# A change to a kernel

A Trainium2 kernel in Tile. Each change is traced through the code before it is run; then its result is given, and at the end why.

## The inputs

From the reference program:

~~~python
D_MODEL = 1024
BATCH = 1
SEQ = 256
DEPTH = 1
HEAD_DIM = 64
ROPE_DIM = HEAD_DIM // 4
ROPE_THETA = 500000.0
DIFF_HEADS = 4
DIFF_V_DIM = 2 * HEAD_DIM
NSA_HEADS = 8
NSA_KV_HEADS = 2
NSA_GROUP = NSA_HEADS // NSA_KV_HEADS
N_BRANCH = 3
CMP_BLOCK = 32
CMP_STRIDE = 16
CMP_HIDDEN = 4 * HEAD_DIM
SEL_BLOCK = 64
SEL_TOP_N = 16
WINDOW = 512
D_FF = 2816
Q_BLOCK = 128
SEL_Q_CHUNK = 64
MIX_WIDTH = DIFF_HEADS * DIFF_V_DIM + NSA_HEADS * HEAD_DIM
IN_SIZES = (DIFF_HEADS * 2 * HEAD_DIM, DIFF_HEADS * 2 * HEAD_DIM, DIFF_HEADS * DIFF_V_DIM,
            NSA_HEADS * HEAD_DIM) + (NSA_KV_HEADS * HEAD_DIM,) * 6 + (NSA_HEADS * N_BRANCH,)
IN_WIDTH = sum(IN_SIZES)
EPS = 1e-6
NEG_INF = -1e30
FORCE_SCORE = 1e9
DEPTH_2 = 2
ATTN_HEADS = 16
ATTN_KV_HEADS = 4
ATTN_GROUP = ATTN_HEADS // ATTN_KV_HEADS
ATTN_HEAD_DIM = 64
ATTN_Q_DIM = ATTN_HEADS * ATTN_HEAD_DIM
ATTN_KV_DIM = ATTN_KV_HEADS * ATTN_HEAD_DIM
ATTN_IN_DIM = ATTN_Q_DIM + 2 * ATTN_KV_DIM
WINDOW_2 = 128
def setup_inputs(seed=0):
    out = dict(first_inputs(seed))
    for name, value in second_inputs(seed + 1).items():
        if name != "x":
            out[name + "_2"] = value
    return out
def setup_inputs(seed=0):
    import zlib
    import numpy as np
    out = dict(_drawn_inputs(seed))
    spreads = {}
    factors = {'lambda_k1': 8.0,
     'lambda_q2': 8.0,
     'cmp_pe_k': 8.0,
     'attn_q_gain_2': 7.648,
     'attn_k_gain_2': 8.0,
     'gdn_norm_2': 3.486,
     'ffn_conv_b_2': 5.572,
     'attn_sinks_2': 8.0}
    for name, (base, spread) in spreads.items():
        noise = np.random.default_rng([zlib.crc32(name.encode()), seed]).standard_normal(out[name].shape)
        drawn = base * np.exp(spread * noise) if base else spread * noise
        out[name] = jnp.asarray(drawn.astype(out[name].dtype))
    for name, factor in factors.items():
        out[name] = (out[name] * factor).astype(out[name].dtype)
    return out
~~~

## The kernel

This version passes the check below. Parts that the changes do not touch are left out, as marked.

~~~python
import numpy as np
from contextlib import ExitStack, nullcontext
import concourse.bass as bass
import concourse.tile as tile
from concourse import mybir
from concourse._compat import with_exitstack
F32 = mybir.dt.float32
BF16 = mybir.dt.bfloat16
F32R = mybir.dt.float32r
I32 = mybir.dt.int32
AF = mybir.ActivationFunctionType
OP = mybir.AluOpType
AX = mybir.AxisListType
PSUM = bass.MemoryType.PSUM
DRAM = bass.MemoryType.DRAM
LAG = 5
NRAW = 3
NBIG = 12
U = 1.3
LEAD = 8
ALT = 'tr', 'lin', 'xn'
CMP = 15.0, 3.0, 0.8
W2K = dict(ws=(4, 4), wp=(2, 2), wt=(2, 1), wa=(2, 1))
NORM = 8.0
EPS = 1e-6
HALVES = slice(0, 64), slice(64, 128)
DEC = "c0", 2.0
CHAIN = 0.85
FILL = "z1", "v0", "kq1", "oa", "z2", "v1", "z3"
ENG = dict(z1=2, v0=3, oa=3, z2=2, z3=2, v1=3)
PRI = dict()
MP = 0, 1
MAGIC = 1597463007.0
BIG = 1e30
INV_FREQ = [1.0, 0.1939227432012558, 0.03760603070259094, 0.007292664609849453,
            0.0014142135623842478, 0.00027424818836152554, 5.3182957344688475e-05,
            1.0313385246263351e-05]
def split_bits(v, bits):
    m, e = np.frexp(v)
    hi = np.ldexp(np.round(m * 2.0 ** bits), int(e) - bits)
    return float(hi), v - hi
def host_consts():
    p = np.arange(128)
    cols, at = [], {}
    def put(name, a):
        a = np.asarray(a, np.float32).reshape(128, -1)
        at[name] = (sum(c.shape[1] for c in cols), a.shape[1])
        cols.append(a)
    put("idn", np.eye(128))
    causal = np.where(p[None, :] <= p[:, None], 0.0, -BIG)
    put("mask", np.concatenate([np.zeros((128, 128)), np.where(p[None, :] > p[:, None], 0.0, -BIG), causal], 1))
# ... lines 52 to 65 left out
    for b in (16,):
        s, d = p[:, None], p[None, :]
        m = (s // (2 * b) == d // (2 * b)) & (s // b % 2 == 0) & (d // b % 2 == 1)
        put(f"lv{b}", np.where(m, -1.0, 0.0) + np.eye(128))
    put("tri", (p[:, None] <= p[None, :]))
    y = np.arange(2)[None, :, None]
    s = np.arange(16)[None, None, :]
# ... lines 73 to 75 left out
    put("mb", np.where(p[:, None] // 16 == np.arange(8)[None, :], 0.5, 0.0))
    return np.ascontiguousarray(np.concatenate(cols, 1)), at
class Kern:
    def __init__(self, ctx, tc, ins, at, out):
        self.tc, self.nc, self.i, self.out = tc, tc.nc, ins, out
        nc = self.nc
        def pool(n, b, **k):
            return ctx.enter_context(tc.tile_pool(name=n, bufs=b, **k))
        self.per = pool("per", 1)
        self.raw = pool("raw", NRAW)
        self.wk = pool("wk", 2)
        self.k = self.flip = 0
        self.turns = {}
        self.alt = False
        self.sm = pool("sm", 2)
        self.big = pool("big", NBIG)
        self.ps = pool("ps", 2, space=PSUM)
        self.dr = pool("dr", 1, space=DRAM)
        self.units, self.gains, self.pend = {}, {}, set()
        self.ahead = LAG
        self.turn = 0
        self.x = [self.per.tile([128, 1024], F32, name=f"x{t}") for t in range(2)]
        for t in range(2):
            nc.sync.dma_start(self.x[t], ins["x"][0, t * 128:t * 128 + 128, :])
        cst = self.per.tile([128, ins["consts"].shape[1]], F32, name="cst")
        nc.sync.dma_start(cst, ins["consts"])
        self.c = {n: cst[:, o:o + w] for n, (o, w) in at.items()}
        self.idn = self.c["idn"]
        self.xTh = self.per.tile([128, 8, 256], F32R, name="xTh")
        self.xTl = self.per.tile([128, 8, 256], F32R, name="xTl")
        self.r = [None, None]
        self.junk = self.per.tile([128, 512], BF16, name="junk")
    def slot(self, name, dt=F32):
        t = self.big.tile([128, 2048], dt, name=name, tag="big")
        if name != "u":
            self.nc.gpsimd.memset(t[:, 0:1].bitcast(F32), 0.0)
        return t
    def work(self, tag, *sh):
        k = self.side(tag)
        t = self.wk.tile([128, 512], F32, name=f"{tag}{k}", bufs=W2K[tag][k])
        if not sh:
            return t
        pat = " ".join("abcd"[:len(sh)])
        n = int(np.prod(sh))
        return t[:, :n].rearrange(f"p ({pat}) -> p {pat}", **dict(zip("abcd", sh))) if len(sh) > 1 else t[:, :n]
    def small(self, name, n, bufs=1, dt=F32):
        sh = [128, n] if isinstance(n, int) else [128, *n]
        return self.sm.tile(sh, dt, name=f"{name}_{self.k}", bufs=bufs)
    def mid(self, name, n=1024, bufs=1, dt=F32):
        return self.wk.tile([128, n], dt, name=f"{name}_{self.side(name)}", bufs=bufs)
    def on(self, k, gen):
        while True:
            was, self.k = self.k, k
            r = next(gen, None)
            self.k = was
            if r is None:
                return
            yield r
    def side(self, tag):
        if tag not in ALT or not self.alt:
            return self.k
        self.turns[tag] = self.turns.get(tag, 1) ^ 1
        return self.turns[tag]
    def bank(self, tag, k=None):
        q = self.ps.tile([128, 512], F32, name=f"{tag}{self.side(tag)}", bufs=2)
        return q if k is None else q.rearrange("p (k n) -> p k n", k=k)
    def unit(self, W, k0, nk, c0, ncol, rows=None, shared=False, eng=None):
        key = (W.tensor.name, W.offset, k0, c0)
        if shared:
            self.pend ^= {key}
        if key in self.units:
            return self.units[key]
        nc = self.nc
        n = nk * ncol
        raw = self.raw.tile([128, 1024], F32, name="raw")
        def v(t):
            return t[:, :n].rearrange("p (k c) -> p k c", c=ncol)
        if rows is None:
            nc.sync.dma_start(v(raw), W[k0 * 128:(k0 + nk) * 128, c0:c0 + ncol]
                              .rearrange("(k p) c -> p k c", p=128))
        else:
            for j, r in enumerate(rows):
                nc.sync.dma_start(raw[j * 64:j * 64 + 64, :ncol], W[r:r + 64, c0:c0 + ncol])
        u = self.slot("u", F32R)
        hi, lo = u[:, :1024], u[:, 1024:]
        with self.sooner("u"):
            nc.scalar.copy(hi[:, :n], raw[:, :n])
            (eng or nc.vector.tensor_tensor)(lo[:, :n], raw[:, :n], hi[:, :n], op=OP.subtract)
        self.units[key] = (v(hi), v(lo))
        return self.units[key]
    def sooner(self, what):
        n = PRI.get(what, 0)
        return self.tc.high_priority(n) if n else nullcontext()
    def pick(self, what):
        n = ENG.get(what, 0)
        v, g = self.nc.vector.tensor_tensor, self.nc.gpsimd.tensor_tensor
        def sub(lo, raw, hi, op):
            self.turn += 1
            (g if n and self.turn % n == 0 else v)(lo, raw, hi, op=op)
        return sub
    def gain(self, g):
        key = (g.tensor.name, g.offset)
        if key not in self.gains:
            t = self.wk.tile([128, 1024], F32, name="gb")
            self.nc.sync.dma_start(t, g[None, :].to_broadcast([128, 1024]))
            self.gains[key] = t
        return self.gains[key]
    def bcast_load(self, pool, name, src, n):
        t = pool.tile([128, n], F32, name=name)
        self.nc.sync.dma_start(t, src[None, :].to_broadcast([128, n]))
        return t
    def split(self, hi, lo, src, col=None):
        if col is None:
            self.nc.scalar.copy(hi, src)
            self.nc.vector.tensor_tensor(lo, src, hi, op=OP.subtract)
        else:
            self.nc.scalar.activation(hi, src, AF.Copy, scale=col)
            self.nc.vector.scalar_tensor_tensor(lo, src, col, hi, op0=OP.mult, op1=OP.subtract)
    def mm3(self, out, xh, xl, wh, wl, first, last):
        mm = self.nc.tensor.matmul
        mm(out, xh, wh, start=first, stop=False)
        mm(out, xh, wl, start=False, stop=False)
        mm(out, xl, wh, start=False, stop=last)
    def rsqrt1(self, s, inv, post, keep):
        g = self.nc.gpsimd
        c = post / inv ** 0.5
        y = self.small(keep, 1, 2)
        h, p = (self.small(f"r{n}", 1) for n in "hp")
        g.tensor_scalar(y.bitcast(I32), s.bitcast(I32), -0.5, MAGIC + np.log2(c) * 2.0 ** 23,
                        op0=OP.mult, op1=OP.add)
        g.tensor_scalar(h, s, -0.5 / c ** 2, None, op0=OP.mult)
        for _ in range(3):
            g.tensor_scalar(p, y, y[:, 0:1], h[:, 0:1], op0=OP.mult, op1=OP.mult)
            g.tensor_scalar(y, p, 1.5, y[:, 0:1], op0=OP.add, op1=OP.mult)
        return y
    def rsqrtn(self, ss, inv, eps, keep=None):
        g = self.nc.gpsimd
        n = ss.shape[1]
        a, p = (self.small(f"r{k}{n}", n) for k in "ap")
        y = self.small(keep, n, 2) if keep else self.small(f"ry{n}", n)
# ... lines 216 to 224 left out
    def rsqrtv(self, ss, eps):
        v = self.nc.vector
        a, y, p = (self.small(f"v{k}", ss.shape[1]) for k in "ayp")
        v.tensor_scalar(a, ss, eps, None, op0=OP.add)
        v.tensor_scalar(y.bitcast(I32), a.bitcast(I32), -0.5, MAGIC, op0=OP.mult, op1=OP.add)
        for _ in range(3):
            v.scalar_tensor_tensor(p, y, -0.5, y, op0=OP.mult, op1=OP.mult)
            v.tensor_tensor(p, p, a, op=OP.mult)
            v.scalar_tensor_tensor(y, p, 1.5, y, op0=OP.add, op1=OP.mult)
        return y
    def row_rsqrt(self, src, post=1.0, keep="ry"):
        nc = self.nc
        ss = [self.small(f"ss{h}", 1) for h in range(2)]
        junk = self.junk
        for h in range(2):
            nc.scalar.activation(junk, src[h], AF.Square, accum_out=ss[h])
        s = self.small("ss", 1)
        nc.gpsimd.tensor_scalar(s, ss[0], ss[1][:, 0:1], EPS * 1024.0, op0=OP.add, op1=OP.add)
        return self.rsqrt1(s, 1.0 / 1024.0, post, keep)
    def prenorm(self, t, g, late):
        nc = self.nc
        x, gb = self.x[t], self.gain(g)
# ... lines 247 to 260 left out
    def transposes(self, srcs):
        p, n = srcs[0].shape
        q = self.bank("tr")
        v = q[:n, :len(srcs) * p].rearrange("n (k p) -> n k p", p=p)
        for j, s in enumerate(srcs):
            self.nc.tensor.transpose(v[:, j, :], s, self.idn[:p, :p])
        return v
    def post_norm(self, t, q, g, scale):
        nc = self.nc
        gb = self.gain(g)
        y = self.mid("xn")
        r = self.row_rsqrt(q, scale)
        sl = [slice(0, 512), slice(512, 1024)]
        for h in range(2):
            nc.vector.tensor_tensor(y[:, sl[h]], q[h], gb[:, sl[h]], op=OP.mult)
        for h in range(2):
            nc.vector.scalar_tensor_tensor(self.x[t][:, sl[h]], y[:, sl[h]], r[:, 0:1],
                                           self.x[t][:, sl[h]], op0=OP.mult, op1=OP.add)
    def residual(self, t, q):
        for h in range(2):
            self.residual_half(t, h, q[h])
    def residual_half(self, t, h, q):
        xs = self.x[t][:, h * 512:h * 512 + 512]
        self.nc.vector.tensor_tensor(xs, q, xs, op=OP.add)
    def linA(self, t, W, c0, ncol, evac, eng=None):
        q = self.bank("lin")
        nk = 2 if ncol > 128 else 8
        for k0 in range(0, 8, nk):
            wh, wl = self.unit(W, k0, nk, c0, ncol, shared=True, eng=eng)
            for k in range(nk):
                kk = k0 + k
# ... lines 292 to 297 left out
    def linK(self, t, W, kts, hh, hl, fin, rows=None, k_off=0, eng=None):
        q = [self.bank("lin") for _ in range(2)]
        for n, k in enumerate(kts):
            wh, wl = self.unit(W, k + k_off, 1, 0, 1024, rows(k) if rows else None, shared=True, eng=eng)
            xh, xl = (z[k // 8][:, k % 8, t * 128:t * 128 + 128] for z in (hh, hl))
            for h in range(2):
                s = slice(h * 512, h * 512 + 512)
                self.mm3(q[h], xh, xl, wh[:, 0, s], wl[:, 0, s], n == 0, n == len(kts) - 1)
            if n == len(kts) - 1:
                fin(t, q)
            yield U
    def linH(self, t, W, kts, hh, hl, fin, rows):
        us = []
        for h in range(2):
            q = self.bank("lin")
            for n, k in enumerate(kts):
                if h == 0:
                    us.append(self.unit(W, k, 1, 0, 1024, rows(k), shared=True))
                xh, xl = (z[0][:, k, t * 128:t * 128 + 128] for z in (hh, hl))
                s = slice(h * 512, h * 512 + 512)
# ... lines 318 to 321 left out
    def linB(self, W, ct, eng=None):
        v = self.bank("lin", 2)
        mm = self.nc.tensor.matmul
        for k0 in (0, 4):
            wh, wl = self.unit(W, k0, 4, ct * 128, 256, eng=eng)
            for j in range(2):
                for k in range(4):
# ... lines 329 to 336 left out
    def conv(self, acc, g, taps, bias):
        nc, n = self.nc, len(taps)
        if bias is None:
            nc.scalar.activation(acc, g, AF.Copy, scale=taps[-1])
        else:
            nc.scalar.activation(acc, g, AF.Identity, bias=bias, scale=taps[-1])
        for d in range(1, n):
            nc.vector.scalar_tensor_tensor(acc[:, d:], g[:, :256 - d], taps[n - 1 - d], acc[:, d:],
                                           op0=OP.mult, op1=OP.add)
    def columns(self, name, rows):
        n = sum(r.shape[0] for r in rows)
        a = self.work("wa", 128)
        o = 0
        for r in rows:
            self.nc.sync.dma_start(a[o:o + r.shape[0], :], r)
            o += r.shape[0]
        q = self.transposes([a[:n, :]])
        c = self.per.tile([128, n], F32, name=name)
        self.nc.scalar.copy(c, q[:, 0, :])
        return c
    def ffn_setup(self):
        i = self.i
        self.fcv = [self.columns(f"cv{l}", [i["ffn_conv_2"][l].rearrange("k (c p) -> (k c) p", p=128),
                                            i["ffn_conv_b_2"][l].rearrange("(c p) -> c p", p=128),
                                            i["gdn_norm_2"]])
                    for l in range(2)]
        self.gnc = self.fcv[0][:, 96:97]
    def glu_lead(self, t, st):
        if "uT" not in st:
            st["uT"] = self.slot("uT").rearrange("p (k n) -> p k n", k=8)
        for c0 in range(0, LEAD * 128, 512):
            def evac(q, c0=c0):
                tmp = self.work("wa")
                self.nc.scalar.activation(tmp, q, AF.Copy, scale=self.r[t][:, 0:1])
                p = self.transposes([tmp[:, j * 128:j * 128 + 128] for j in range(4)])
                self.nc.scalar.copy(st["uT"][:, c0 // 128:c0 // 128 + 4, t * 128:t * 128 + 128], p)
            yield from self.linA(t, st["Wu"], c0, 512, evac)
    def rms_row(self):
        nc = self.nc
        p = self.bank("tr")
        for t in range(2):
            d = self.work("wa", 128)
            nc.gpsimd.tensor_scalar(d, self.idn, self.r[t][:, 0:1], None, op0=OP.mult)
            nc.tensor.matmul(p[:, t * 128:t * 128 + 128], self.c["tri"][:, 127:128].to_broadcast([128, 128]), d,
                             start=True, stop=True)
        row = self.wk.tile([128, 256], F32, name="rrow", bufs=1)
        nc.scalar.copy(row, p[:, 0:256])
        return row[:, None, :].to_broadcast([128, 2, 256])
    def glu_both(self, st):
        nc = self.nc
        row = self.rms_row()
        hh, hl = st["hh"], st["hl"] = [], []
        setups = st.get("setups", [])
        for c in range(0, st["FF"] // 128, 2):
            if setups and c >= 4:
                setups.pop(0)()
            if c % 8 == 0:
                for z, n in ((hh, "hh"), (hl, "hl")):
                    z.append(self.slot(n, F32R).rearrange("p (k n) -> p k n", k=8))
            self.flip ^= 1
            self.k = self.flip
            g = self.linB(st["Wg"], c)
            sg = self.work("ws", 2, 256)
            if "conv" in st:
                cv = self.fcv[st["conv"]]
# ... lines 402 to 410 left out
            if c >= LEAD:
                nc.gpsimd.tensor_tensor(sg, sg, row, op=OP.mult)
            u = st["uT"][:, c:c + 2, :] if c < LEAD else self.linB(st["Wu"], c)
            h = self.work("wp", 2, 256)
            nc.vector.tensor_tensor(h, sg, u, op=OP.mult)
            self.split(*(z[c // 8][:, c % 8:c % 8 + 2, :] for z in (hh, hl)), h)
            yield 4 * U if c < LEAD else 8 * U
    def glu(self, t, st):
        yield from self.glu_lead(t, st)
        yield lambda: self.glu_both(st)
        yield from self.linK(t, st["Wd"], range(st["FF"] // 128), st["hh"], st["hl"], st["fin"])
    def rope_tables(self, tabs, r):
        out = [self.small(f"rt{k}", 16) for k in range(2)]
        for o, z in zip(out, tabs):
            self.nc.gpsimd.tensor_scalar(o, z, r, None, op0=OP.mult)
        return out
    def rope(self, q, d, cos, sin):
        nc = self.nc
        sh = list(q.shape[:-1]) + [16]
        n = int(np.prod(sh[1:]))
        a = self.mid("ra", 128)[:, :n]
# ... lines 432 to 443 left out
    def mask(self, t, kind):
        m = self.c["mask"].rearrange("p (b n) -> p b n", n=128)
        return m[:, 2:3] if t == 0 else m[:, kind::2 - kind]
    def scores(self, lhs, rhs, nk):
        v = self.bank("tr")[:, :len(lhs) * nk].rearrange("p (h k) -> p h k", k=nk)
        for j, (a, b) in enumerate(zip(lhs, rhs)):
            self.nc.tensor.matmul(v[:, j, :], a, b, start=True, stop=True)
        return v
    def softmax(self, q, mask, scale=None, sink=None):
        nc = self.nc
        H, nk = q.shape[1:]
        s = self.work("ws", H, nk)
        mx, nm, rs, r = (self.small(n, 4, 4) for n in ("mx", "nm", "rs", "rr"))
# ... lines 457 to 475 left out
    def probsT(self, s):
        H, nk = s.shape[1:]
        nb = nk // 128
        p = self.transposes([s[:, h, b * 128:b * 128 + 128] for b in range(nb) for h in range(H)])
        o = self.work("wp", nb * H, 128)
        self.nc.any.tensor_copy(o, p)
        return o.rearrange("p (b h) n -> p b h n", b=nb)
    def pipelined(self, items, depth=2):
        q = []
        for start, finish in items:
            q.append((finish, start()))
            yield 1.5
            if len(q) >= depth:
                f, a = q.pop(0)
                f(a)
                yield 1.2
        for f, a in q:
            f(a)
            yield 1.2
    def kv_pair(self, qT, kT, v, on, mask, first, last, scale=(None, None), sink=(None, None),
                gate=(None, None)):
        nc = self.nc
        hg, nk = len(qT[0]), kT[0].shape[1]
        nb = nk // 128
        def start():
            q = [self.bank("tr")[:, :hg * nk].rearrange("p (h k) -> p h k", k=nk) for _ in range(2)]
            for j in range(hg):
                for g in range(2):
                    nc.tensor.matmul(q[g][:, j, :], qT[g][j], kT[g], start=True, stop=True)
            out = []
            for g in range(2):
                s, r = self.softmax(q[g], mask, scale[g], sink[g])
                if gate[g] is not None:
                    nc.vector.tensor_tensor(r[:, :hg], r[:, :hg], gate[g], op=OP.mult)
                out.append((s, r))
            return out
        def finish(a):
            pT = []
            for s, r in a:
                for j in range(hg):
                    nc.vector.tensor_scalar(s[:, j, :], s[:, j, :], r[:, j:j + 1], None, op0=OP.mult)
                pT.append(self.probsT(s))
            for kb in range(nb):
                for g in range(2):
                    nc.tensor.matmul(on(g), v[g][kb], pT[g][:, kb], start=(first and kb == 0),
                                     stop=(last and kb == nb - 1), skip_group_check=True)
        return start, finish
    def mix_setup(self):
        nc, i = self.nc, self.i
        l4 = self.work("wa", 4, 64)
        for j, n in enumerate(("lambda_q1", "lambda_k1", "lambda_q2", "lambda_k2")):
            nc.sync.dma_start(l4[:, j, :], i[n][0][None, :].to_broadcast([128, 64]))
        pr = self.work("wa", 2, 64)
        nc.vector.tensor_tensor(pr, l4[:, 0::2, :], l4[:, 1::2, :], op=OP.mult)
        sm = self.sm.tile([128, 2], F32, name="lsum")
        nc.vector.tensor_reduce(sm, pr, axis=AX.X, op=OP.add)
        nc.scalar.activation(sm, sm, AF.Exp)
        self.lam = self.per.tile([128, 1], F32, name="lam")
        nc.vector.tensor_scalar(self.lam, sm[:, 0:1], sm[:, 1:2], 0.8 - 0.6, op0=OP.subtract, op1=OP.add)
        self.subln = self.bcast_load(self.per, "subln", i["diff_subln"][0], 128)
        nc.vector.tensor_scalar(self.subln, self.subln, 0.8, None, op0=OP.mult)
        self.w2 = self.per.tile([128, 2, 2, 64], F32, name="w2")
        for j, n in enumerate(("cmp_k_w2", "cmp_v_w2")):
            nc.sync.dma_start(self.w2[:, j], i[n][0].rearrange("(k p) c -> p k c", p=128))
        self.pe = self.columns("pe", [i[n][0].rearrange("(k a) d -> k (a d)", a=2)
                                      for n in ("cmp_pe_k", "cmp_pe_v")])
    def split_slots(self, st):
        for n in ("mh", "ml"):
            st[n] = [self.slot(n, F32R).rearrange("p (k n) -> p k n", k=8)]
    def carve(self, tiles):
        tiles = list(tiles)
        o = 2048
        cur = None
        def take(*sh):
            nonlocal o, cur
            n = int(np.prod(sh))
            if o + n > 2048:
                cur, o = tiles.pop(0), 0
            v = cur[:, o:o + n]
            o += n
            return v.rearrange("p (a b) -> p a b", a=sh[0]) if len(sh) == 2 else v
        return take
    def mix_alloc(self, st):
        take = self.carve([self.slot(f"mx{k}") for k in range(3)])
        st["qdT"] = [take(4, 128) for _ in range(2)]
        st["kdT"] = take(4, 256)
        st["dv"] = [take(512) for _ in range(2)]
        st["nqT"] = [take(4, 128) for _ in range(2)]
        st["kT"] = [take(256) for _ in range(2)]
        st["v"] = [[take(128) for _ in range(2)] for _ in range(2)]
        st["gate"] = [take(8, 3) for _ in range(2)]
        st["vcB"] = take(8, 64)
        self.split_slots(st)
        st["kcvc"] = self.dr.tile([256, 256], F32, name="kcvc")
    def mixer(self, t, st):
# ... lines 571 to 573 left out
        W = i["w_in"][0]
# ... lines 575 to 577 left out
        rh = self.small("rh", 1)
        nc.gpsimd.tensor_scalar(rh, r, 0.5, None, op0=OP.mult)
        nk = 128 * (t + 1)
        mask = self.mask(t, 0)
        def heads(dst_of):
            def evac(q):
                d = self.work("wa")
                nc.scalar.activation(d, q, AF.Copy, scale=r)
                self.rope(q.rearrange("p (h d) -> p h d", d=64), d.rearrange("p (h d) -> p h d", d=64), cos, sin)
                p = self.transposes([d[:, j * 128:j * 128 + 128] for j in range(4)])
                nc.any.tensor_copy(dst_of, p)
            return evac
        def ev_dv(q):
            nc.scalar.activation(st["dv"][t], q, AF.Copy, scale=r)
        def ev_nq(q):
            d = self.work("wa")
            dv = d.rearrange("p (i g d) -> p g i d", i=4, g=2)
            qv = q.rearrange("p (g i d) -> p g i d", g=2, i=4)
            nc.scalar.activation(dv, qv, AF.Copy, scale=r)
            self.rope(qv, dv, cos, sin)
            p = self.transposes([d[:, j * 128:j * 128 + 128] for j in range(4)])
            nc.any.tensor_copy(st["nqT"][t], p)
        def kv_branch(q, b):
            d = self.mid("kr", 128, 2)
            nc.scalar.activation(d, q[:, 0:128], AF.Copy, scale=r)
            self.rope(q[:, 0:128].rearrange("p (h d) -> p h d", d=64), d.rearrange("p (h d) -> p h d", d=64), cos, sin)
            p = self.transposes([d])
            nc.any.tensor_copy(st["kT"][b][:, ts], p[:, 0, :])
            nc.scalar.activation(st["v"][b][t], q[:, 128:256], AF.Copy, scale=r)
        def ev_4(q):
            d = self.work("wa", 256)
            nc.scalar.activation(d, q[:, 0:256], AF.Copy, scale=r)
            nc.sync.dma_start(st["kcvc"][ts, :], d)
            kv_branch(q[:, 256:512], 0)
        def ev_5(q):
            kv_branch(q[:, 0:256], 1)
            g = st["gate"][t]
            nc.scalar.activation(g, q[:, 256:280].rearrange("p (h b) -> p h b", b=3), AF.Tanh, scale=rh[:, 0:1])
            nc.vector.tensor_scalar(g, g, 0.5, 0.5, op0=OP.mult, op1=OP.add)
        def rows(k):
            return None if k < 4 else (512 + (k - 4) * 64, 768 + (k - 4) * 64)
        def proj(*chunks):
            for c0, ev in chunks:
                yield from self.linA(t, W, c0, min(512, 2840 - c0), ev)
        def spare():
            if t == 1:
                yield CMP[0]
                yield from self.compress(st)
        yield from proj((2048, ev_4))
        yield from merge(spare(), self.mix_rest(t, st, proj, heads, ev_dv, ev_nq, ev_5, nk, mask, rows))
    def mix_rest(self, t, st, proj, heads, ev_dv, ev_nq, ev_5, nk, mask, rows):
        ts = slice(t * 128, t * 128 + 128)
        yield from proj((0, heads(st["qdT"][t])), (512, heads(st["kdT"][:, :, ts])), (1024, ev_dv))
        yield from merge(self.diff(t, st, nk, mask), proj((1536, ev_nq), (2560, ev_5)))
        out = self.linK(t, self.i["w_out"][0], range(8), st["mh"], st["ml"], st["fin"], rows)
        yield from self.nsa(t, st, nk, mask)
        yield from out
# ... lines 635 to 639 left out
            def start():
                pr = []
                for m in range(2):
                    rw = slice(m * 64, m * 64 + 64)
                    q = self.scores([st["qdT"][t][rw, h0 + j, :] for j in range(hg)],
                                    [st["kdT"][rw, h0 + j, :nk] for j in range(hg)], nk)
                    pr.append(self.softmax(q, mask))
                return pr
# ... lines 648 to 664 left out
        yield from self.pipelined([item(h0) for h0 in range(0, 4, hg)])
# ... lines 666 to 683 left out
        def on(h0):
            def get(g):
                if not box:
                    box.append(self.bank("lin"))
                return box[0][HALVES[g], h0 * 128:(h0 + hg) * 128]
            return get
        items = []
# ... lines 691 to 706 left out
    def compress(self, st):
# ... lines 708 to 725 left out
        for a, n in enumerate(("cmp_k_w1", "cmp_v_w1")):
            for k0 in range(0, 16, 4):
                raw = self.raw.tile([128, 1024], F32, name="raw")
# ... lines 729 to 754 left out
        kb = self.sm.tile([128, 32], F32, name="kcB", bufs=1)
# ... lines 756 to 793 left out
    def swa_setup(self):
# ... lines 795 to 798 left out
        self.nsink = self.per.tile([128, 16], F32, name="nsink")
        nc.vector.tensor_scalar(self.nsink, self.sink, -1.0, None, op0=OP.mult)
        pi = self.sm.tile([128, 2], I32, name="pos_i")
        nc.sync.dma_start(pi, i["positions_2"][0].rearrange("(t p) -> p t", p=128))
        pf = self.sm.tile([128, 2], F32, name="pos_f")
        nc.vector.tensor_copy(pf, pi)
        sh = [128, 2, 8]
        a, k = (self.sm.tile(sh, F32, name=n) for n in ("ang", "angk"))
# ... lines 807 to 816 left out
        hp = self.sm.tile([128, 1], F32, name="halfpi")
        nc.vector.memset(hp, float(np.pi / 2))
        ab = self.sm.tile(sh, F32, name="anga")
        nc.vector.scalar_tensor_tensor(ab, a, -1.0, a, op0=OP.mult, op1=OP.max)
        self.cs2 = self.per.tile([128, 2, 2, 16], F32, name="cs2")
# ... lines 822 to 824 left out
    def swa(self, t, st):
# ... lines 826 to 833 left out
        W = i["attn_w_in_2"][0]
        cos, sin = self.cs2[:, 0, t, :], self.cs2[:, 1, t, :]
        r = self.r[t][:, 0:1]
        def ev_q(ch):
            def evac(q):
# ... lines 839 to 847 left out
                rq = st["rq", t, ch] = self.rsqrtn(ss, 1.0, 64.0 * EPS, "rq")
                nc.gpsimd.tensor_scalar(rq, rq, r, None, op0=OP.mult)
                p = self.transposes([d[:, j * 128:j * 128 + 128] for j in range(4)])
                nc.any.tensor_copy(st["qT"][t][:, ch * 4:ch * 4 + 4, :], p)
            return evac
        def ev_kv(q):
# ... lines 854 to 863 left out
            rk = self.rsqrtn(ss, 1.0 / 64.0, EPS)
            nc.gpsimd.tensor_scalar(rk, rk, r, None, op0=OP.mult)
            nc.vector.tensor_tensor(dv, dv, rk[:, :, None].to_broadcast([128, 4, 64]), op=OP.mult)
            p = self.transposes([d[:, j * 128:j * 128 + 128] for j in range(2)])
            nc.any.tensor_copy(st["kT"][:, :, ts], p)
        def rows(k):
            p, j = divmod(k, 4)
            return ((8 * p + j) * 64, (8 * p + 4 + j) * 64)
# ... lines 872 to 878 left out
    def swa_heads(self, t, st, p):
# ... lines 880 to 883 left out
        def on(h0):
            def get(g):
                if not box:
                    box.append(self.bank("lin"))
                return box[0][HALVES[g], h0 * 128:(h0 + hg) * 128]
            return get
        items = []
        for h0 in range(0, 4, hg):
            items.append(self.kv_pair(
                [[st["qT"][t][r, p * 4 + h0 + j, :] for j in range(hg)] for r in HALVES],
                [st["kT"][r, p, :nk] for r in HALVES],
# ... lines 895 to 897 left out
                sink=[[z[:, kv * 4 + h0:kv * 4 + h0 + hg] for z in (self.sink, self.nsink)] for kv in (2 * p, 2 * p + 1)]))
        yield from self.pipelined(items)
        ts = slice(t * 128, t * 128 + 128)
        self.split(st["mh"][0][:, p * 4:p * 4 + 4, ts], st["ml"][0][:, p * 4:p * 4 + 4, ts],
                   box[0].rearrange("p (k n) -> p k n", n=128))
        yield 1.0
    def gdn_setup(self):
        nc, i = self.nc, self.i
        self.dtb = self.bcast_load(self.per, "dtb", i["gdn_dt_bias_2"][0], 16)
        self.nal = self.bcast_load(self.per, "nal", i["gdn_a_log_2"][0], 16)
        nc.scalar.activation(self.nal, self.nal, AF.Exp)
        nc.vector.tensor_scalar(self.nal, self.nal, -1.0, None, op0=OP.mult)
        self.gcv = self.columns("gcv", [i["gdn_conv_2"][0].rearrange("k (c p) -> (k c) p", p=128)])
    def gdn_alloc(self, st):
        st["gcD"] = [self.dr.tile([16, 128], F32, name=f"gcD{z}") for z in range(2)]
        st["beta"] = self.sm.tile([128, 2, 16], F32, name="beta", bufs=1)
        for n in ("gc", "ngc", "eg", "sc", "kq", "oh", "ol", "sz", "M", "Q"):
            st[n] = {}
    def gdn_slots(self, st, hf):
        for n in "MQ":
            st[n][hf] = self.slot(n).rearrange("p (h n) -> p h n", h=16)
    def gdn_ba(self, t, st, q):
        nc, g = self.nc, self.nc.gpsimd
        def sm(n):
            return self.small(n, 16)
        be = st["beta"][:, t]
        nc.scalar.activation(be, q[:, 0:16], AF.Tanh, scale=0.5)
        g.tensor_scalar(be, be, 0.5, 0.5, op0=OP.mult, op1=OP.add)
        xa, e, d, s, s2 = (sm(f"sp{k}") for k in range(5))
        nc.vector.tensor_tensor(xa, q[:, 16:32], self.dtb, op=OP.add)
        nc.vector.scalar_tensor_tensor(e, xa, -1.0, xa, op0=OP.mult, op1=OP.max)
        nc.scalar.activation(e, e, AF.Exp, scale=-1.0)
        g.tensor_scalar(xa, xa, 0.0, None, op0=OP.max)
        g.tensor_scalar(d, e, 2.0, None, op0=OP.add)
        nc.vector.reciprocal(d, d)
        g.tensor_tensor(s, e, d, op=OP.mult)
        g.tensor_tensor(s2, s, s, op=OP.mult)
        g.tensor_scalar(d, s2, 1.0 / 15.0, None, op0=OP.mult)
        for k in (13, 11, 9, 7, 5, 3):
            nc.vector.scalar_tensor_tensor(d, d, 1.0 / k, s2, op0=OP.add, op1=OP.mult)
        nc.vector.scalar_tensor_tensor(d, d, 1.0, s, op0=OP.add, op1=OP.mult)
        nc.vector.scalar_tensor_tensor(d, d, 2.0, xa, op0=OP.mult, op1=OP.add)
        gg = sm("gg")
        g.tensor_tensor(gg, d, self.nal, op=OP.mult)
        p = self.bank("tr")
        nc.tensor.matmul(p[:, 0:16], self.c["tri"], gg, start=True, stop=True)
        nc.tensor.matmul(p[:, 16:32], self.c["tri"][:, 127:128].to_broadcast([128, 128]), gg, start=True, stop=True)
        gc, ngc, eg = sm("gc"), sm("ngc"), sm("eg")
        nc.vector.tensor_copy(gc, p[:, 0:16])
        nc.vector.tensor_scalar(ngc, p[:, 0:16], -1.0, None, op0=OP.mult)
        if t == 0:
            nc.vector.tensor_tensor(eg, p[:, 16:32], gc, op=OP.subtract)
            nc.scalar.activation(eg, eg, AF.Exp)
        else:
            nc.scalar.activation(eg, gc, AF.Exp)
            st["neg"] = sm("neg")
            g.tensor_scalar(st["neg"], eg, -1.0, None, op0=OP.mult)
        tp = self.transposes([gc])
        gT = self.mid("kr", 128, 2)
        nc.scalar.copy(gT[:16, :], tp[:, 0, :])
        nc.sync.dma_start(st["gcD"][t], gT[:16, :])
        st["gc"][t], st["ngc"][t], st["eg"][t] = gc, ngc, eg
    def lin_z(self, t, st, ch):
        nc, hf = self.nc, ch // 2
        if hf not in st["sz"]:
            z = self.slot("sz")
            st["sz"][hf] = [z[:, :1024], z[:, 1024:]]
        d = st["sz"][hf][t][:, ch % 2 * 512:ch % 2 * 512 + 512]
        def evac(q):
            th = self.work("wa")
            nc.scalar.activation(th, q, AF.Tanh, scale=0.5)
            nc.vector.scalar_tensor_tensor(d, th, 1.0, q, op0=OP.add, op1=OP.mult)
        yield from self.linA(t, self.i["gdn_w_in_2"][0], 4096 + ch * 512, 512, evac, self.pick(f"z{ch}"))
    def gdn(self, t, st):
        i = self.i
        if "gcD" not in st:
            self.gdn_alloc(st)
        yield from self.linA(t, i["gdn_w_in_2"][0], 6144, 32, lambda q: self.gdn_ba(t, st, q))
        yield from self.lin_z(t, st, 0)
        yield lambda: self.gdn_both(st)
        self.gdn_gate(t, st, 1)
        yield from self.linK(t, i["gdn_w_out_2"][0], range(8), st["oh"][1], st["ol"][1], st["fin"], k_off=8)
    def gdn_conv_pair(self, ct, eng=None):
        nc, cv = self.nc, self.gcv
        self.flip ^= 1
        self.k = self.flip
        g = self.linB(self.i["gdn_w_in_2"][0], ct, eng)
        a = self.work("ws", 2, 256)
        for j in range(2):
            self.conv(a[:, j, :], g[:, j, :], [cv[:, k * 32 + ct + j:k * 32 + ct + j + 1] for k in range(4)], None)
        return a
    def gdn_kq(self, st, hf):
        nc = self.nc
        st["ss", hf] = ss = self.sm.tile([128, 2, 2, 4], F32, name="kqss", bufs=2)
# ... lines 992 to 1025 left out
        def core(hf):
            yield from self.gdn_keys(st, hf)
            yield from self.gdn_base(st, hf)
        def lag(g, t=4 * U):
            yield t
            yield from g
        def z(*chs):
            def tile_z(t):
                for ch in chs:
                    yield from self.lin_z(t, st, ch)
            return merge(self.on(0, tile_z(0)), self.on(1, lag(tile_z(1))))
        def then(*gs):
            for g in gs:
                yield from g
        def out_a():
            yield from merge(*(self.on(t, lag(g) if t else g) for t, g in enumerate(
                self.linK(t, i["gdn_w_out_2"][0], range(8), st["oh"][0], st["ol"][0], self.residual, eng=self.pick("oa"))
                for t in range(2))))
        def gate_a():
            for t in range(2):
                self.gdn_gate(t, st, 0)
                yield 4.0
        def decays(hf):
            self.gdn_slots(st, hf)
            for t in range(2):
                yield from self.gdn_decay(t, st, hf)
        def main(g):
            return self.on(0, g)
        def extra(g):
            return self.on(1, g)
        done = set()
        def after(flag, g):
            while flag not in done:
                yield 0.5
            yield from g
        def mark(flag, g):
            yield from g
            done.add(flag)
# ... lines 1064 to 1086 left out
    def gdn_keys(self, st, hf):
        nc, g = self.nc, self.nc.gpsimd
        kq = st["kq"][hf]
        M, Q = st["M"][hf], st["Q"][hf]
        st["kt"] = self.wk.tile([128, 4, 128], F32, name="kt", bufs=1)
# ... lines 1092 to 1129 left out
    def gdn_base(self, st, hf):
        nc = self.nc
        M = st["M"][hf]
# ... lines 1133 to 1153 left out
        T = tb.rearrange("p (i k) -> p i k", k=16)
# ... lines 1155 to 1170 left out
    def gdn_merges(self, st, hf):
# ... lines 1172 to 1176 left out
        R = [slice(32 * b, 32 * b + 32) for b in range(4)]
        def banks():
            return [self.bank("tr", 16) for _ in range(2)]
        Y = self.work("wp", 16, 32)
# ... lines 1181 to 1201 left out
        Y = self.work("wp", 16, 32)
# ... lines 1203 to 1219 left out
        for z in range(2):
# ... lines 1221 to 1227 left out
            Y = self.work("wp", 8, 64)
# ... lines 1229 to 1235 left out
    def gdn_apply(self, st, hf):
# ... lines 1237 to 1239 left out
        for t in range(2):
            ro, sc = ro_[t], st["sc"][t, hf]
            ts = slice(t * 128, t * 128 + 128)
            for q in range(2):
                hs = slice(q * 4, q * 4 + 4)
                X = X0[:, (t * 2 + q) * 4:(t * 2 + q) * 4 + 4, :]
                if t == 1:
                    p = self.bank("tr", 4)
                    for j in range(2):
                        nc.tensor.matmul(p[:, 2 * j:2 * j + 2, :], kq[:, q * 2 + j, ts],
                                         S1[:, q * 4 + 2 * j:q * 4 + 2 * j + 2, :], start=True, stop=True)
                    for j in range(4):
# ... lines 1252 to 1255 left out
                    for j in range(2):
                        nc.tensor.matmul(p[:, 2 * j:2 * j + 2, :], kq[:, 4 + q * 2 + j, ts],
                                         S1[:, q * 4 + 2 * j:q * 4 + 2 * j + 2, :], start=True, stop=True)
                    qs = self.work("wt", 4, 128)
# ... lines 1260 to 1264 left out
                for j in range(4):
                    nc.tensor.matmul(p[:, j, :], X[:, j, :], ro[:, q * 4 + j, :], start=True, stop=True)
                u = self.work("wp", 4, 128)
                nc.scalar.copy(u, p)
                if t == 0:
# ... lines 1270 to 1274 left out
                    for j in range(2):
                        nc.tensor.matmul(p[:, 2 * j:2 * j + 2, :], kt[:, q * 2 + j, :], ud[:, 2 * j:2 * j + 2, :],
                                         start=True, stop=True)
                    nc.scalar.copy(S1[:, hs, :], p)
                yield 2.0
                p = self.bank("tr", 4)
                for j in range(4):
                    nc.tensor.matmul(p[:, j, :], Q[:, t * 8 + q * 4 + j, :], u[:, j, :], start=True, stop=True)
                if t == 0:
                    nc.any.tensor_copy(ro[:, hs, :], p)
# ... lines 1285 to 1289 left out
            for h in range(8):
                nc.scalar.activation(junk[:, h % 4 * 128:h % 4 * 128 + 128], ro[:, h, :], AF.Square, accum_out=ss[:, h:h + 1])
            g = nc.gpsimd
            f = self.small("of", 8, 4)
            g.tensor_tensor(ss, ss, sc["q2"], op=OP.mult)
# ... lines 1295 to 1298 left out
    def gdn_gate(self, t, st, hf):
# ... lines 1300 to 1308 left out
        for q in range(2):
            p = self.transposes([ro[:, q * 4 + j, :] for j in range(4)])
            self.split(*(st[n][hf][0][:, q * 4:q * 4 + 4, ts] for n in ("oh", "ol")), p, self.gnc)
    def prog(self, t, stages):
        for st in stages:
            self.prenorm(t, st["pre"], st.get("late", True))
            yield NORM
            yield from st["run"](t, st)
        self.nc.sync.dma_start(self.out[0, t * 128:t * 128 + 128, :], self.x[t])
    def build(self, upto=99, first=0):
        i = self.i
        def post(g, scale):
            return lambda t, q: self.post_norm(t, q, g, scale)
        def swiglu(n):
            return dict(run=self.glu, pre=i[n + "_norm_pre"][0], Wg=i[n + "_w_gate"][0], Wu=i[n + "_w_up"][0],
                        Wd=i[n + "_w_down"][0], FF=2816, fin=post(i[n + "_norm_post"][0], 0.5))
        def cglu(l):
            up = i["ffn_w_up_2"][l]
            return dict(run=self.glu, pre=i["ffn_norm_2"][l], Wg=up[:, 0:3072], Wu=up[:, 3072:6144],
                        Wd=i["ffn_w_down_2"][l], FF=3072, fin=self.residual, conv=l)
        stages = [swiglu("ff1"),
                  dict(run=self.mixer, pre=i["mix_norm_pre"][0], fin=post(i["mix_norm_post"][0], 1.0)),
                  swiglu("ff2"),
                  dict(run=self.swa, pre=i["mixer_norm_2"][0], fin=self.residual),
                  cglu(0),
                  dict(run=self.gdn, late=False, pre=i["mixer_norm_2"][1], fin=self.residual),
                  cglu(1)][first:upto]
        stages[0]["setups"] = [self.mix_setup, self.swa_setup, self.ffn_setup, self.gdn_setup]
        if first:
            for f in stages[0].pop("setups"):
                f()
        drive(self.on(0, self.prog(0, stages)), self.on(1, self.prog(1, stages)), LAG * U, lambda: len(self.pend) <= self.ahead)
def merge(*gens):
    live = [[0.0, n, g] for n, g in enumerate(gens)]
    now = 0.0
    while live:
        s = min(live)
        r = next(s[2], None)
        if r is None:
            live.remove(s)
            new = min(live)[0] if live else s[0]
        else:
            s[0] += r
            new = min(live)[0]
        new = max(new, now)
        if new > now or r is not None:
            yield new - now
        now = new
def slow(gen, f):
    for r in gen:
        yield r * f
def drive(g0, g1, lag, room):
    gens, clock, at = (g0, g1), [0.0, lag], [None, None]
    while at != ["end", "end"]:
        free = [n for n in range(2) if at[n] is None]
        if not free:
            for _ in at[0]():
                pass
            clock, at = [0.0, lag], [None, None]
            continue
        n = min(free, key=lambda k: (clock[k], k))
        if len(free) == 2 and not room():
            n = 1
        r = next(gens[n], "end")
        if isinstance(r, (int, float)):
            clock[n] += r
        else:
            at[n] = r
@with_exitstack
def tile_two_blocks(ctx, tc, ins, at, out, upto=99, first=0):
    Kern(ctx, tc, ins, at, out).build(upto, first)
_INS = ['x', 'ff1_norm_pre', 'ff1_w_gate', 'ff1_w_up', 'ff1_w_down', 'ff1_norm_post', 'mix_norm_pre', 'w_in',
        'lambda_q1', 'lambda_k1', 'lambda_q2', 'lambda_k2', 'diff_subln', 'cmp_pe_k', 'cmp_k_w1', 'cmp_k_w2',
# ... lines 1382 to 1386 left out
def kernel(**inputs):
    import concourse.bacc as _bacc
    from concourse.bass_utils import run_bass_kernel_spmd as _run
    nc = _bacc.Bacc("TRN2", target_bir_lowering=False, num_devices=1)
    consts, at = host_consts()
    arrays, ins = {}, {}
    for name in _INS + ["consts"]:
        a = consts if name == "consts" else np.ascontiguousarray(inputs[name])
        arrays[f"in_{name}_dram"] = a
        ins[name] = nc.dram_tensor(f"in_{name}_dram", a.shape, mybir.dt.from_np(a.dtype), kind="ExternalInput").ap()
    out = nc.dram_tensor("out_0_dram", (1, 256, 1024), F32, kind="ExternalOutput").ap()
    with tile.TileContext(nc, schedule_with_timeline_sim=True) as tc:
        tile_two_blocks(tc, ins, at, out)
    r = _run(nc, [arrays], core_ids=[0])
    return r.results[0]["out_0_dram"]
~~~

## The check

Each version is built for the chip and then run in the instruction-level simulator with its race detector on. The run must end, and the outputs must be finite and agree with the reference within bounds. A version can fail by a data race, a semaphore race, a deadlock, NaN or inf, wrong values, a read of memory that it has not written, or a refusal by the build. The simulator fills memory that was never written with NaN and refuses most reads of bytes that still belong to an earlier tile. Tile gives a tile its slot at its first write; tiles of one tag take their slots in the order in which the code first writes them, while other ready work may be reordered; a deadlock over slots is found when the kernel is built.

## Change 1, to the kernel above

~~~diff
--- before.py
+++ after.py
@@ -95,16 +95,21 @@
         self.ahead = LAG
         self.turn = 0
         self.x = [self.per.tile([128, 1024], F32, name=f"x{t}") for t in range(2)]
-        for t in range(2):
-            nc.sync.dma_start(self.x[t], ins["x"][0, t * 128:t * 128 + 128, :])
-        cst = self.per.tile([128, ins["consts"].shape[1]], F32, name="cst")
-        nc.sync.dma_start(cst, ins["consts"])
-        self.c = {n: cst[:, o:o + w] for n, (o, w) in at.items()}
+        self.load_x(0)
+        self.cst = self.per.tile([128, ins["consts"].shape[1]], F32, name="cst")
+        nc.sync.dma_start(self.cst[:, :128], ins["consts"][:, :128])
+        self.c = {n: self.cst[:, o:o + w] for n, (o, w) in at.items()}
         self.idn = self.c["idn"]
+        self.one = self.per.tile([128, 1], F32, name="one")
+        nc.gpsimd.memset(self.one, 1.0)
         self.xTh = self.per.tile([128, 8, 256], F32R, name="xTh")
         self.xTl = self.per.tile([128, 8, 256], F32R, name="xTl")
         self.r = [None, None]
         self.junk = self.per.tile([128, 512], BF16, name="junk")
+    def load_x(self, t):
+        self.nc.sync.dma_start(self.x[t], self.i["x"][0, t * 128:t * 128 + 128, :])
+    def const_setup(self):
+        self.nc.sync.dma_start(self.cst[:, 128:], self.i["consts"][:, 128:])
     def slot(self, name, dt=F32):
         t = self.big.tile([128, 2048], dt, name=name, tag="big")
         if name != "u":
@@ -377,7 +382,7 @@
         for t in range(2):
             d = self.work("wa", 128)
             nc.gpsimd.tensor_scalar(d, self.idn, self.r[t][:, 0:1], None, op0=OP.mult)
-            nc.tensor.matmul(p[:, t * 128:t * 128 + 128], self.c["tri"][:, 127:128].to_broadcast([128, 128]), d,
+            nc.tensor.matmul(p[:, t * 128:t * 128 + 128], self.one.to_broadcast([128, 128]), d,
                              start=True, stop=True)
         row = self.wk.tile([128, 256], F32, name="rrow", bufs=1)
         nc.scalar.copy(row, p[:, 0:256])
@@ -941,7 +946,7 @@
         g.tensor_tensor(gg, d, self.nal, op=OP.mult)
         p = self.bank("tr")
         nc.tensor.matmul(p[:, 0:16], self.c["tri"], gg, start=True, stop=True)
-        nc.tensor.matmul(p[:, 16:32], self.c["tri"][:, 127:128].to_broadcast([128, 128]), gg, start=True, stop=True)
+        nc.tensor.matmul(p[:, 16:32], self.one.to_broadcast([128, 128]), gg, start=True, stop=True)
         gc, ngc, eg = sm("gc"), sm("ngc"), sm("eg")
         nc.vector.tensor_copy(gc, p[:, 0:16])
         nc.vector.tensor_scalar(ngc, p[:, 0:16], -1.0, None, op0=OP.mult)
@@ -1333,10 +1338,14 @@
                   cglu(0),
                   dict(run=self.gdn, late=False, pre=i["mixer_norm_2"][1], fin=self.residual),
                   cglu(1)][first:upto]
-        stages[0]["setups"] = [self.mix_setup, self.swa_setup, self.ffn_setup, self.gdn_setup]
+        stages[0]["setups"] = [self.const_setup, self.mix_setup, self.swa_setup, self.ffn_setup, self.gdn_setup]
         if first:
             for f in stages[0].pop("setups"):
                 f()
+        self.gain(stages[0]["pre"])
+        if "Wu" in stages[0]:
+            self.unit(stages[0]["Wu"], 0, 2, 0, 512)
+        self.load_x(1)
         drive(self.on(0, self.prog(0, stages)), self.on(1, self.prog(1, stages)), LAG * U, lambda: len(self.pend) <= self.ahead)
 def merge(*gens):
     live = [[0.0, n, g] for n, g in enumerate(gens)]
~~~

### Trace

1. The hunks in order.
 - `__init__`: x0 is loaded through `load_x(0)`. `cst` becomes `self.cst`, and only columns 0:128 are loaded here. A new `one` tile [128,1] F32 in pool `per` is memset by gpsimd.
 - New methods: `load_x(t)`, and `const_setup`, which loads columns 128 onward.
 - `rms_row`: the stationary operand of the matmul becomes `self.one.to_broadcast([128, 128])`. It was a `tri` column slice.
 - `gdn_ba`: the same replacement, into PSUM columns 16:32 of a "tr" bank.
 - `build`: `const_setup` goes first in `setups`. Before `drive` come an early `gain`, an early `unit(Wu, 0, 2, 0, 512)` without `shared`, and `load_x(1)`.

2. Is `self.i` set before `load_x(0)`? The first line of `__init__` is `self.tc, self.nc, self.i, self.out = tc, tc.nc, ins, out`, and `self.x` is built just before the call. Both names exist. `load_x(0)` writes x[0] from rows 0..127. The names close.

3. Does `idn` lie in columns 0:128? `put("idn", np.eye(128))` is the first put, so `at["idn"] = (0, 128)`. The early DMA covers exactly that range. `self.c` holds slices of the same tile, so Tile sees the overlap between each later read and the DMA write that covers its columns. Everything but `idn` depends on `const_setup` having been traced earlier.

4. When is `const_setup` traced? In `glu_both`, `if setups and c >= 4: setups.pop(0)()` runs with c stepping by 2. At c=4 `const_setup` pops, at 6 `mix_setup`, at 8 `swa_setup`, at 10 `ffn_setup`, at 12 `gdn_setup`. FF//128 = 22, so c reaches 20 and all five run. Formerly four ran at c=4..10; each now shifts by one trip.

5. Is a non-`idn` constant read before c=4 of the first stage? The order is `prenorm` for t=0 and 1, then `glu_lead`, then `glu_both`, whose first line calls `rms_row`.
 - `rms_row` read `tri` at column 127 before; it now reads `self.one`, whose memset is in `__init__`. This removes the one early reader among the printed lines.
 - `glu_lead` uses `transposes`, which reads `self.idn`.
 - `linA` and `linB` call `unit`, `bank` and matmul; their remainders are partly left out, as is `prenorm`. Printed `split` and `row_rsqrt` read no constant table.
 The mapping closes on the printed lines.

6. Do the setups themselves read constants? `mix_setup` calls `columns`, which calls `transposes` with `idn`. `swa_setup` is partly left out; `const_setup` precedes it in any case. `ffn_setup` and `gdn_setup` also use `columns`. Since `const_setup` goes first, all later constant readers are traced after the write. The mixer's `mask` and `tri` in `gdn_ba` come in later stages.

7. Does moving the setups one trip later break a consumer? In `glu_both`, `fcv` is used only under `if "conv" in st`, and ff1 has no `conv`. `lam`, `subln`, `pe` and `w2` belong to the mixer, which starts after `drive` finishes the `glu_both` callable. `gdn_setup` at c=12 precedes its stage by far. Timing changes only within the trace order. The scratch tags, such as `wa`, rotate with `self.k = self.flip` from the previous trip. The flip at each trip alternates, so the `wa{k}` parity of each setup changes. `W2K["wa"]` is (2, 1). `mix_setup` takes two `wa` tiles: `l4`, then `pr`, then a third through `columns`.

8. Does that parity deadlock? `flip` starts at 0. The pop comes before `self.flip ^= 1`, so the pop at trip c uses the k left by the previous trip. Trip c=0 sets k=1, c=2 sets 0, c=4 sets 1. Before: `mix_setup` at c=4 ran with k=0, two `wa0` bufs. Now it runs at c=6 with k=1, where `wa1` has one buffer. `ALT` lists 'tr', 'lin', 'xn', so `side("wa")` returns k plainly.
 `l4` is first written by the four DMAs into `wa1`. `pr` is a second `wa1` tile, written by `nc.vector.tensor_tensor(pr, l4[:, 0::2, :], l4[:, 1::2, :], op=OP.mult)`, which reads `l4`.
 With one slot, `pr`'s slot comes at this first write. The slot is released only when `l4`'s accessors have finished, and this very instruction is one of them. So the instruction waits for the release of the tile it reads itself.

9. Could `pr` escape that? `work` allocates with `name=f"{tag}{k}"` and `bufs=W2K[tag][k]`, so both tiles carry the name `wa1` and `bufs=1`; the tag defaults to a name, so they share one slot. Is `self.k` certainly 1 at c=6? `glu_both` is called from `drive` through `at[0]()` and iterated outside `on`, so k is what the body sets. The callable comes from g0, and `on` restores k after each `next`, but the body of `glu_both` is not under `on`. No printed line between `self.k = self.flip` at c=4 and the pop at c=6 alters k: `linB`, `work` and `split` do not set it in print. Lines 402 to 410 lie inside `if "conv" in st` at least in part and are left out, as are parts of `linB`.
 Is the flip 0 at the start? `self.k = self.flip = 0`, and printed togglers are `glu_both` and `gdn_conv_pair`, the latter far later. So c=0 gives 1, c=2 gives 0, c=4 gives 1.
 The original at c=4 had k=0 and two slots, which is consistent with passing: `l4` and `pr` both live, and the third `wa0` in `columns` waits for `l4`, which is free after `pr`.

10. The other setups: `ffn_setup` moves from k=1 to k=0 and `gdn_setup` from k=0 to k=1. `columns` takes one `wa` tile at a time and reads it into a `per` tile, so one buffer serves. `swa_setup` is partly left out.

11. Other new operands. `one.to_broadcast([128,128])` is a stationary SBUF operand with step 0 along the free axis, the same form as the `tri` slice, F32 with 128 partitions. `tri[:, 127]` is `p <= 127`, all ones, so values match. `rms_row` reads `one` after its memset.

12. The early `unit`. `linA` at ncol=512 has nk=2, and c0=0, k0=0 match the key `(W.tensor.name, W.offset, 0, 0)`. Without `shared`, `pend` is untouched; the two later shared calls toggle it on and off and return the cached views. The first calls `slot("u")`, taking one of 12 `big` slots before `uT`. In the prior order `uT` was first, so the order swaps by one, with 12 slots far from full. `gain` caches `gb`, default bufs 2. `load_x(1)` precedes `drive`, and `prenorm` of t=1 is traced later. All close.

13. Weighing. Loads and ones close by their lines. The finding is step 8: `mix_setup` shifted to c=6 has k=1, where `wa` has one slot, while `pr` is first written by an instruction that reads `l4`. It is certain on every schedule, and the build should find the cycle over the slot. The forecast is a deadlock.

Verdict before the run: it deadlocks (chance of passing: 4 in 100).

### Result

The version deadlocked.

~~~text
DeadlockException: Deadlock detected!
Tile wa1_547 (needed by I-548, InstTensorTensor from kernel.py::534) is waiting for a slot of tag 'wa1' (without tag= or offset=, a tile's tag is its name) of pool 'wk' (bufs=1); all of that tag's slots are held by wa1_542.
Tile gb_5330 (needed by I-5331, InstDMACopy from kernel.py::185) is waiting for a slot of tag 'gb' (without tag= or offset=, a tile's tag is its name) of pool 'wk' (bufs=2); all of that tag's slots are held by gb_3495, gb_3525.
Tile u_2213 (needed by I-2214, InstTensorCopy from kernel.py::167) is waiting for a slot of tag 'big' of pool 'big' (bufs=12); all of that tag's slots are held by mh_2087, ml_2089, mx0_2081, mx1_2083, mx2_2085, u_2101, u_2112, u_2123, u_2134, u_2161, u_2172, u_2196.
Tile raw_2293 (needed by I-2294, InstDMACopy from kernel.py::159) is waiting for a slot of tag 'raw' (without tag= or offset=, a tile's tag is its name) of pool 'raw' (bufs=3); all of that tag's slots are held by raw_2211, raw_2243, raw_2275.
If the tiles on a line above must be live at the same time, raise bufs= for their tag or give some of them another tag.
  line 1407, in kernel: with tile.TileContext(nc, schedule_with_timeline_sim=True) as tc:
~~~

## Trying a fix

Step 8 found it: `wa1_547` is `pr`, `wa1_542` is `l4`, and I-548 is the multiply needing both with bufs=1. Starting the pops at c=2 absorbs `const_setup` and returns `mix_setup` to c=4, k=0, where `wa0` has two slots.

~~~diff
--- before.py
+++ after.py
@@ -394,5 +394,5 @@
         setups = st.get("setups", [])
         for c in range(0, st["FF"] // 128, 2):
-            if setups and c >= 4:
+            if setups and c >= 2:
                 setups.pop(0)()
             if c % 8 == 0:
~~~

`const_setup` takes no `wa` tile, so k=1 at c=2 does not matter; the four old setups regain c=4, 6, 8, 10 and their old parities. No slot or space is added by the patch. The `gb`, `big` and `raw` waits likely follow from the first. What remains is the early `unit`, which writes a `u` slot before `uT`, and left-out readers of constants; both look harmless. Chance of passing: 91 in 100.

The patched version passed the check.

The run confirms that starting the pops at c=2 clears the slot cycle, and the `gb`, `big` and `raw` waits went with it; the patched version was not run on a chip. The patch cures the fault for the check and adds no ordering rule. It traces the rest of the constants one trip earlier. `mix_setup` still depends on parity; a separate tag for `pr` would end that. The risk about constant readers rested on left-out lines.

## Why change 1 failed

The check's text gives the rule: a tile gets its slot at its first write. An instruction that reads one tile and first writes another of the same tag therefore needs two slots, since the tile it reads is not released before it has run. Before the change, `l4` and `pr` were protected only by parity: `mix_setup` ran at c=4 with k=0, and `wa=(2, 1)` gives `wa0` two slots.

On a chip. The build stops while the instructions are being ordered, so no program exists and nothing reaches a chip.

The trace in hindsight. Step 8 decided it, and the message's tag `wa1` settles step 9's doubt about k. Step 10 is false where it says "`ffn_setup` moves from k=1 to k=0 and `gdn_setup` from k=0 to k=1". The k at pops c=4, 6, 8, 10, 12 is 0, 1, 0, 1, 0, so `ffn_setup` moves from 0 to 1 and `gdn_setup` from 1 to 0. The finding does not rest on that. Steps 5, 6 and 10 lean partly on left-out lines (`prenorm`, `linB`, `swa_setup`). The patched version passes with the rest of the change in place, which fits step 8.

To carry over. When an entry is added to a list popped once per trip, recount the trip and parity at which every later entry runs, and compare the slots of each tag it then uses with the tiles of that tag that must be live together, such as one that an instruction reads and one that it first writes.
